# A change to a kernel

A Trainium2 kernel in raw Bass. Each change is traced through the code before it is run; then its result is given, and at the end why.

## The inputs

From the reference program:

~~~python
D_MODEL = 1024
BATCH = 1
SEQ = 256
DEPTH = 1
HEAD_DIM = 64
A_GROUPS = 4
A_WIDTH = A_GROUPS * HEAD_DIM
CHUNK = 128
B_HEADS = 6
B_WIDTH = B_HEADS * HEAD_DIM
DIL_PAIRS = ((128, 1), (512, 4), (2048, 16))
C_HEADS_PER_GROUP = 2
C_GROUPS = len(DIL_PAIRS)
C_HEADS = C_GROUPS * C_HEADS_PER_GROUP
C_WIDTH = C_HEADS * HEAD_DIM
C_DILATIONS = tuple(d for (w, d) in DIL_PAIRS for _ in range(C_HEADS_PER_GROUP))
N_OFFSETS = DIL_PAIRS[0][0] // DIL_PAIRS[0][1] + 1
MIX_WIDTH = A_WIDTH + B_WIDTH + C_WIDTH
IN_WIDTH = 2 * A_WIDTH + 3 * B_WIDTH + 3 * C_WIDTH
Q_BLOCK = 128
D_FF = 2816
CONV_WIDTH = 3
ROPE_THETA = 10000.0
EPS = 1e-6
N_MOD = 6
DEPTH_2 = 2
GRID_W = 64
N_HEADS = 16
N_KV_HEADS = 4
HEAD_DIM_2 = D_MODEL // N_HEADS
GROUP = N_HEADS // N_KV_HEADS
ATTN_QKV = N_HEADS * HEAD_DIM_2 + 2 * N_KV_HEADS * HEAD_DIM_2
GLA_HEADS = 4
GLA_DK = D_MODEL // 2 // GLA_HEADS
GLA_DV = D_MODEL // GLA_HEADS
GLA_QK = GLA_HEADS * GLA_DK
GLA_V = GLA_HEADS * GLA_DV
def setup_inputs(seed=0):
    out = dict(first_inputs(seed))
    for name, value in second_inputs(seed + 1).items():
        if name != "x":
            out[name + "_2"] = value
    return out
def setup_inputs(seed=0):
    import zlib
    import numpy as np
    out = dict(_drawn_inputs(seed))
    spreads = {}
    factors = {'g_sgu': 3.627,
     'conv_b': 2.971,
     'attn_q_norm_2': 8.0,
     'attn_k_norm_2': 6.744,
     'gla_b_gate_2': 3.091,
     'gla_out_norm_2': 3.114}
    for name, (base, spread) in spreads.items():
        noise = np.random.default_rng([zlib.crc32(name.encode()), seed]).standard_normal(out[name].shape)
        drawn = base * np.exp(spread * noise) if base else spread * noise
        out[name] = __import__('jax').numpy.asarray(drawn.astype(out[name].dtype))
    for name, factor in factors.items():
        out[name] = (out[name] * factor).astype(out[name].dtype)
    return out
~~~

## The kernel

This version passes the check below. Parts that the changes do not touch are left out, as marked.

~~~python
from contextlib import ExitStack
import numpy as np
import concourse.bass as bass
from concourse import mybir
ALU = mybir.AluOpType
ACT = mybir.ActivationFunctionType
AX = mybir.AxisListType
F32 = mybir.dt.float32
F32R = mybir.dt.float32r
P = 128
D = 1024
S = 256
# ... lines 13 to 17 left out
FF_STEPS = D_FF // S
MLP_STEPS = 4 * D // S
GLA_IN = 3104
CHUNK = KT * S
RAW_SLOTS = 4
SPLIT_SLOTS = 3
SP3 = 3 * P
ADA_BANK = 7
# ... lines 26 to 50 left out
ROWS = [
# ... lines 52 to 87 left out
    out["after"], out["twice"] = np.tile(k > q, (1, TT)), np.tile(1.0 + (k == q), (1, TT))
# ... lines 89 to 95 left out
def weight_stream():
    ada = [("ada", p, q) for p in range(2, 6) for q in range(4)]
    s = []
    for q in range(4):
        s += [("ada", p, q) for p in (1, 0) if q < 2] + [("rows_in", q)]
    for n in range(FIRST_CHUNKS, 11):
        s += [("in", n)] + [ada.pop(0) for _ in range(ADA_BESIDE[n])]
    for n in range(4):
        s += [("out", n)] + [ada.pop(0) for _ in range(ADA_BESIDE_OUT[n])]
    s += [("gate", 0), ("val", 0)] + ada
    for i in range(1, FF_STEPS + 1):
        s += [("gate", i), ("val", i)] if i < FF_STEPS else []
        s += [("down", i - 1)]
    s += [("qkv", n) for n in range(6)]
# ... lines 110 to 115 left out
            s += [("mlp_in", layer, i)] if i < MLP_STEPS else []
            s += [("mlp_out", layer, i - 1)] if i > 0 else []
    return s
STREAM = weight_stream()
LOAD_OF = {key: n for n, key in enumerate(STREAM)}
SPLITS = [key for key in STREAM if key[0] != "ada"]
# ... lines 122 to 130 stand in the diff
        s += {1: [("angles",)], 2: [("sines",)], 3: [("round", 4), ("round_low", 4)]}[q]
    s += [("rows_high", 3, 0), ("rows_high", 3, 1), ("rows_low", 3, 0), ("rows_low", 3, 1),
          ("evict", 0), ("evict", 1), ("rope", 0), ("round", 5), ("evict", 2), ("evict", 3)]
    extra = {4: [("rope", 1), ("rope", 2), ("w_sp",), ("rows", 2), ("rows", 3), ("rows", 4)],
             5: [("win_a", 0), ("win_a", 1)],
             6: [("win_a", 2), ("win_a", 3), ("stick_a", 0), ("stick_a", 1)],
             7: [("win_a", 4), ("win_a", 5), ("v_norm",), ("stick_b", 0), ("stick_b", 1), ("high_in", 9)],
             8: [("gate_mix",), ("mod", 2), ("low_in", 9), ("stick_a", 2), ("stick_a", 3), ("high_in", 10)],
             9: [("stick_a", 4), ("stick_b", 2), ("win_b",), ("stick_b", 3), ("stick_a", 5)],
             10: [("stick_b", 4), ("stick_b", 5), ("win_c", 0), ("win_c", 1), ("split", 1, 0), ("split", 1, 1),
                  ("stick_c", 0), ("win_c", 2), ("win_c", 3), ("win_d", 0), ("stick_c", 1), ("split", 1, 2),
                  ("win_c", 4), ("win_c", 5), ("win_d", 1), ("split", 1, 3), ("stick_c", 2), ("mod", 3),
                  ("win_d", 2), ("split", 1, 4), ("split", 1, 5), ("split", 1, 6), ("split", 1, 7)]}
    for n in range(FIRST_CHUNKS, 11):
        s.append(("in", n))
        s += [ada.pop(0) for _ in range(ADA_BESIDE[n])]
        s += extra.get(n, [])
    s.append(("gains", 1))
    for n in range(4):
        s += [("mod", 4)] if n == 3 else []
        s += [("project", "out", n)] + [ada.pop(0) for _ in range(ADA_BESIDE_OUT[n])]
    s += [("gains", 2), ("ada", 5, 0), ("root", 1), ("quarters", 1), ("ada", 5, 1), ("total", 1), ("ada", 5, 2),
          ("scaled", 1), ("ada", 5, 3)]
    for i in range(FF_STEPS + 1):
        s += [("ff_up", i)] if i < FF_STEPS else []
        s += [("mod", 5), ("gains", 3)] if i == 1 else []
        s += [("down", "down", i - 1)] if i > 0 else []
    s += [("add_down", "down"), ("unscaled", 3)] + [("squares", 2, n) for n in range(4)]
    s += [("qkv", 0), ("quarters", 2), ("qkv", 1, 0), ("sums",), ("qkv", 1, 1), ("k_a", 0), ("k_a", 1),
          ("qkv", 2, 0), ("r_cols", 3), ("k_b", 0), ("k_b", 1), ("q_a", 0), ("values",), ("qkv", 2, 1), ("q_a", 1),
          ("k_c",), ("q_b", 0), ("q_scale", 0), ("qkv", 3, 0), ("q_a", 2), ("att_a", 0), ("att_exps", 0),
          ("qkv", 3, 1), ("q_a", 3), ("att_a", 1), ("att_exps", 1), ("att_scale", 0), ("q_b", 1), ("q_scale", 1),
          ("qkv", 4, 0), ("att_b", 0), ("att_a", 2), ("att_exps", 2), ("q_a", 4), ("att_scale", 1), ("qkv", 4, 1), ("att_o", 0),
          ("att_y", 0), ("att_b", 1), ("q_a", 5), ("att_a", 3), ("att_exps", 3), ("att_scale", 2), ("q_b", 2), ("q_scale", 2),
          ("qkv", 5, 0), ("att_o", 1), ("att_y", 1), ("att_b", 2), ("q_a", 6), ("att_a", 4), ("att_exps", 4), ("att_scale", 3),
          ("qkv", 5, 1), ("q_a", 7), ("att_o", 2), ("att_b", 3), ("q_turn", 6), ("att_scale", 4), ("split", 4, 0), ("split", 4, 1), ("att_y", 2), ("reserve", 4), ("att_a", 5), ("att_exps", 5), ("q_b", 3), ("q_turn", 7),
# ... lines 167 to 172 left out
    for layer in range(2):
        i = 4 + 2 * layer
        if layer == 1:
            s += [("unscaled", 5)] + [("squares", 5, n) for n in range(4)]
            s += [("gla", 0), ("gla", 1, 0), ("quarters", 5), ("gla", 1, 1), ("total", 5)]
# ... lines 178 to 186 left out
            s += [("gla", 12), ("gla_in", 12), ("silu", 6), ("silu", 7), ("head_sum", 2), ("head_sum", 3),
                  ("head_root", 2), ("head_root", 3), ("down", "gla_out", 0), ("head_norm", 2), ("head_norm", 3)]
            s += [("head_gate", j) for j in range(4, 8)] + [("down", "gla_out", 1)] + [("split", 7, k) for k in range(4, 8)]
            s += [("down", "gla_out", 2), ("down", "gla_out", 3), ("add_down", "gla_out")]
        s += [("unscaled", i)] + [("squares", i, n) for n in range(4)] + [("mlp_up", layer, 0), ("quarters", i)]
        s += [("mlp_up", layer, 1, 0), ("total", i), ("mlp_act", layer, 0), ("mlp_up", layer, 1, 1)]
        for n in range(1, MLP_STEPS + 1):
# ... lines 194 to 196 left out
            s += [("down", "mlp_out", layer, n - 1)] if layer == 0 else [("down_rows", n - 1)]
# ... lines 198 to 201 left out
SUMMED = {("down",): 3, ("wo",): 4, ("mlp_out", 0): 5, ("gla_out",): 6}
X_OF_NORM = {3: 2, 4: 4, 5: 5, 6: 6}
SET_OF_NORM = {0: 0, 1: 2, 3: 3, 4: 5, 5: 6, 6: 8}
LAST_USE = {0: ("in", 10), 1: ("out", 3), 2: ("val", FF_STEPS - 1), 3: ("qkv", 5), 4: ("wo", 3),
            5: ("mlp_in", 0, MLP_STEPS - 1), 6: ("gla", 12), 7: ("gla_out", 3), 8: ("mlp_in", 1, MLP_STEPS - 1)}
FIRST_USE = {("out", 0), ("gate", 0), ("qkv", 0), ("mlp_in", 0, 0), ("mlp_in", 1, 0)}
USES = {"in": 0, "out": 1, "gate": 2, "val": 2, "qkv": 3, "gla": 6}
def build(nc, a, out, known):
    marks, banks, counts, sems = {}, {}, {}, {}
    ctx = ExitStack()
    with ctx:
        def sb(name, shape, dt=F32):
            return ctx.enter_context(nc.sbuf_tensor(name, shape, dt))
# ... lines 215 to 218 left out
        def mark(name, *event, by=1):
            counts[name] = counts.get(name, 0) + by
            assert (name, *event) not in marks, (name, event)
            marks[(name, *event)] = (name, counts[name])
            return sem(name), by
# ... lines 224 to 226 left out
        def at(*event):
            name, value = (event[0], 1) if known is None else known[0][event]
            return sem(name), value
        raw = sb("raw", [P, RAW_SLOTS, CHUNK])
        w_hi = sb("w_hi", [P, SPLIT_SLOTS, CHUNK], F32R)
        w_lo = sb("w_lo", [P, SPLIT_SLOTS, CHUNK], F32R)
        const = sb("const", [P, CONST_COLS])
        rows = sb("rows", [P, len(ROWS), P])
        cols = sb("cols", [P, N_COLS])
        mod = sb("mod", [P, 48])
        gain = sb("gain", [P, 4, KT])
        c_rep = sb("c_rep", [P, KT, 32])
        ada = sb("ada", [P, 2, D])
# ... lines 240 to 255 left out
        psum = [ctx.enter_context(nc.psum_tensor(f"psum{b}", [P, 512], F32)) for b in range(8)]
# ... lines 257 to 268 left out
        ring = {"n": 0, "last": {}, "set": range(ADA_BANK), "chunks": 0}
        def evacuated(*job):
            name = "act_read" if known is not None and ("act_read", *job) in known[0] else "dve_read"
            return at(name, *job)
        def take(pe, *job):
            if job[0] == "in":
                b = IN_BANKS[ring["chunks"] % len(IN_BANKS)]
                ring["chunks"] += 1
            else:
                b = ring["set"][ring["n"] % len(ring["set"])]
                ring["n"] += 1
            if b in ring["last"]:
                pe.wait_ge(*evacuated(*ring["last"][b]))
            ring["last"][b] = job
            banks[job] = b
            return psum[b]
        def first_sum(n, m):
            return psum[n][:, m * S:(m + 1) * S]
        def bank(*job):
            return psum[0 if known is None else known[1][job]]
# ... lines 289 to 354 left out
        def _(sp):
# ... lines 356 to 391 left out
            def load_rows(j):
                at_row = 0
                for name, n in ROWS[j].items():
                    if name in ("q_norm", "k_norm"):
                        g = a[f"attn_{name}_2"]
                        for e in range(2):
                            sp.dma_start(rows[at_row:at_row + 1, j, e * HD:(e + 1) * HD], g)\
                                .then_inc(*mark(f"rows{j}_landed", name, e, by=16))
                    else:
# ... lines 401 to 409 left out
                        sp.dma_start(rows[at_row:at_row + n, j, :], v)\
                            .then_inc(*mark(f"rows{j}_landed", name, by=16))
                    at_row += n
            def load_const(part):
                o, n = CONST_PARTS[part]
                sp.dma_start(const[:, o:o + n], a["const"][:, o:o + n]).then_inc(*mark(f"{part}_landed", 0, by=16))
            def load_positions():
                sp.dma_start(pos_i[:, :], a["positions"].broadcast_to([P, S])).then_inc(*mark("pos_landed", 0, by=16))
            def load_mixers():
                load_const("more_const")
                sp.wait_ge(*at("ada_added", 1, 2))
                sp.dma_start(w_sp_r, a["w_sp"][0].rearrange("g t s -> t g s")).then_inc(*mark("w_sp_landed", 0, by=16))
# ... lines 422 to 437 left out
            for n, key in enumerate(STREAM):
                if n in between:
                    between[n]()
                if n >= RAW_SLOTS:
# ... lines 442 to 444 left out
                    else:
                        sp.wait_ge(*at("w_lo", SPLIT_OF[old]))
# ... lines 447 to 474 left out
        def _(act):
            done = {"hi": 0}
            def weights_upto(n):
                while done["hi"] <= min(n, len(SPLITS) - 1):
# ... lines 479 to 481 left out
                    if m >= SPLIT_SLOTS:
                        act.wait_ge(*at("chunk_used", m - SPLIT_SLOTS))
# ... lines 484 to 518 left out
            def quarters(i):
# ... lines 520 to 544 left out
            def setup():
# ... lines 546 to 550 left out
            def ada_sums(p, q):
                if q == 3:
                    act.wait_ge(*at("ada_added", p, 3))
                    if p > 1:
                        act.wait_ge(*(at("job", "mod", p - 2, 3) if p < 4 else at("job", "mod", p - 2)))
                    act.activation(ada[:, p % 2, 0:512], bank("ada", p)[:, :], ACT.Copy).then_inc(*mark("act_read", "ada", p))
            def part(p, q):
                act.wait_ge(*at("ada_added", p, q))
                act.activation(ada[:, p, q * S:q * S + S], bank("ada", p, q)[:, 0:S], ACT.Copy)\
                    .then_inc(*mark("act_read", "ada", p, q))
            def turn_x():
# ... lines 562 to 571 left out
            def root(i):
# ... lines 573 to 579 left out
            def first(q):
                act.wait_ge(*at("dve_read", "mod", 0, q))
# ... lines 582 to 594 left out
            def take_in(n):
                for m in range(2):
                    job = ("in", n, m)
                    t = 2 * n + m
                    if n == IN_U:
                        act.wait_ge(*at("job", "w_sp", 0))
# ... lines 601 to 649 left out
            def ff_up(i):
# ... lines 651 to 664 left out
                for f in range(2):
                    act.wait_ge(*at("job", "val", i, f))
                    if i > 0:
                        act.wait_ge(*at("hidden_lo", "down", i - 1, f))
# ... lines 669 to 675 left out
                for f in range(2):
                    act.wait_ge(*at("ff_product", i, f))
                    if i >= 2 and f == 0:
                        act.wait_ge(*at("chunk_used", SPLIT_OF[("down", i - 2)]))
                    act.activation(a_hi[:, 2 * (i % 2) + f, :], ff_v[:, f, :], ACT.Copy)\
                        .then_inc(*mark("hidden_hi", "down", i, f))
            def down(*key):
# ... lines 683 to 686 left out
            def qkv(n, m=0):
# ... lines 688 to 813 left out
            def finish():
                act.wait_ge(*at("w_lo", len(SPLITS) - 1))
# ... lines 816 to 836 left out
            steps = {"setup": setup, "ada": ada_sums, "turn_x": turn_x, "sines": sines, "root": root, "round": round_first, "part": part, "evict": evict, "first": first, "scaled": scaled,
                     "split": split, "silu": silu, "unscaled": unscaled,
                     "squares": squares, "quarters": quarters, "total": total, "in": take_in, "high_in": high_in, "v_norm": v_norm,
                     "stick_a": stick_a, "stick_b": stick_b, "win_a": win_a, "win_b": win_b, "win_c": win_c,
                     "project": project, "heads_out": heads_out, "ff_up": ff_up, "down": down, "qkv": qkv, "q_a": q_a,
# ... lines 842 to 844 left out
            for step in schedule():
                if step[0] in steps:
                    steps[step[0]](*step[1:])
        @block.vector
        def _(dve):
            done = {"lo": 0}
            def weights_lo_upto(n):
                while done["lo"] <= min(n, len(SPLITS) - 1):
# ... lines 853 to 857 left out
                    if key[0] == "rows_in":
                        low, full, high = banded(w_lo, m % SPLIT_SLOTS), banded_raw(r % RAW_SLOTS), banded(w_hi, m % SPLIT_SLOTS)
# ... lines 860 to 862 left out
                        dve.tensor_tensor(w_lo[:, m % SPLIT_SLOTS, QK:CHUNK], raw[:, r % RAW_SLOTS, QK:CHUNK],
                                          w_hi[:, m % SPLIT_SLOTS, QK:CHUNK].bitcast(F32), ALU.subtract).then_inc(*mark("w_lo", m))
                    else:
                        dve.tensor_tensor(chunk(w_lo, m % SPLIT_SLOTS, key), chunk_raw(r % RAW_SLOTS, key),
                                          chunk(w_hi, m % SPLIT_SLOTS, key).bitcast(F32), ALU.subtract)\
                            .then_inc(*mark("w_lo", m))
# ... lines 869 to 871 left out
            def take_in(n):
# ... lines 873 to 876 left out
            def down(*key):
# ... lines 878 to 880 left out
            def qkv(n, m=0):
                if n == 0:
                    dve.wait_ge(*at("late_const_landed", 0))
                if m == (1 if n == 3 else 0):
                    ahead(("qkv", n))
# ... lines 886 to 924 left out
                                             op0=ALU.mult, op1=ALU.mult).then_inc(*mark("r_eps", 0))
                    dve.wait_ge(*at("r_eps", 0))
                    dve.reciprocal(r_eps[:, TT:2 * TT], r_eps[:, 0:TT]).then_inc(*mark("r_eps", 1))
            def columns(j):
                dve.wait_ge(*at("job", "rows", j))
                o = COL_AT[next(iter(ROWS[j]))]
# ... lines 931 to 936 stand in the diff
                for j in range(1, 4, 2):
                    dve.wait_ge(*at("job", "x", j))
                    dve.tensor_copy(x_t[:, 2 * j:2 * j + 2, :], bank("x", j)[:, :].rearrange("p (k s) -> p k s", k=2))\
                        .then_inc(*mark("dve_read", "x", j))
                    for k in (2 * j, 2 * j + 1):
                        same(("x_new", 0, k), ("dve_read", "x", j))
            def angles():
# ... lines 944 to 954 left out
                for j, part in enumerate(TWO_PI):
                    dve.wait_ge(*at("reduce", 3 + j))
                    dve.scalar_tensor_tensor(out=angle[:, 4, :], in0=angle[:, 5, :], scalar=-part,
# ... lines 958 to 967 left out
            def mask_w_sp():
                dve.wait_ge(*at("more_const_landed", 0))
                for g in range(4):
                    dve.wait_ge(*at("job", "w_sp", 0))
                    dve.tensor_tensor(w_sp_t[:, g, :], bank("w_sp", 0)[:, g * P:(g + 1) * P], cst("upto"), ALU.mult)\
                        .then_inc(*(mark("dve_read", "w_sp", 0) if g == 3 else mark("w_sp_masked", g)))
            def modulation(p, q=None):
                if q is not None:
                    dve.wait_ge(*at("job", "mod", p, q))
                    o = KT * p + 2 * q
                    groups = bank("mod", p, q)[:, 0:S:32].rearrange("p (b g) -> p b g", g=4)
                    dve.tensor_reduce(mod[:, o:o + 2], groups, AX.X, ALU.add).then_inc(*mark("mod_summed", p, q))
                    dve.wait_ge(*at("mod_summed", p, q))
                    dve.wait_ge(*at("cols", 1))
                    dve.tensor_tensor(mod[:, o:o + 2], mod[:, o:o + 2], col("b_ada", o, 2), ALU.add)\
                        .then_inc(*mark("dve_read", "mod", p, q))
                    return
                dve.wait_ge(*at("job", "mod", p))
                sums = mod[:, KT * p:KT * p + KT].rearrange("p (h b) -> p b h", h=2)
                bias = col("b_ada", KT * p, KT).rearrange("p (h b) -> p b h", h=2)
                groups = bank("mod", p)[:, 0:512:32].rearrange("p (b k h) -> p b h k", k=2, h=2)
                dve.tensor_reduce(sums, groups, AX.X, ALU.add).then_inc(*mark("mod_summed", p))
                dve.wait_ge(*at("mod_summed", p))
                dve.tensor_tensor(sums, sums, bias, ALU.add).then_inc(*mark("dve_read", "mod", p))
            def gains(n, q=0):
                if n == 0:
                    dve.wait_ge(*at("dve_read", "mod", 1, q))
                    k = slice(2 * q, 2 * q + 2)
                    dve.scalar_tensor_tensor(out=gain[:, 0, k], in0=mod[:, KT + 2 * q:KT + 2 * q + 2], scalar=1.0,
                                             in1=col("g_mix", 2 * q, 2), op0=ALU.add, op1=ALU.mult)\
                        .then_inc(*mark("gains", 0, q))
                elif n == 1:
                    dve.wait_ge(*at("dve_read", "mod", 2))
                    dve.tensor_scalar(gain[:, 2, :], mod[:, 16:24], 1.0, None, ALU.add).then_inc(*mark("gains", 1))
                elif n == 2:
                    dve.wait_ge(*at("dve_read", "mod", 4))
                    dve.scalar_tensor_tensor(out=gain[:, 1, :], in0=mod[:, 32:40], scalar=1.0,
                                             in1=col("g_ffn", 0, KT), op0=ALU.add, op1=ALU.mult)\
                        .then_inc(*mark("gains", 2))
                else:
                    dve.wait_ge(*at("dve_read", "mod", 5))
                    dve.tensor_scalar(gain[:, 3, :], mod[:, 40:48], 1.0, None, ALU.add).then_inc(*mark("gains", 3))
                    dve.wait_ge(*at("gains", 3))
# ... lines 1011 to 1013 left out
            def quarter_normed(i, q):
                dve.wait_ge(*at("rstd", i))
                dve.wait_ge(*at("gains", i, q))
                for k in (2 * q, 2 * q + 1):
                    normed(i, k)
            def round_half(q):
                r, m = LOAD_OF[("rows_in", q)], SPLIT_OF[("rows_in", q)]
                dve.wait_ge(*landed(r))
                if m >= SPLIT_SLOTS:
                    dve.wait_ge(*at("chunk_used", m - SPLIT_SLOTS))
                dve.tensor_copy(banded(w_hi, m % SPLIT_SLOTS)[:, :, :, 1, :], banded_raw(r % RAW_SLOTS)[:, :, :, 1, :])\
# ... lines 1025 to 1029 left out
            def low_of_scaled(i, k):
                dve.wait_ge(*at("high", SET_OF_NORM[i], k))
                dve.scalar_tensor_tensor(out=h_lo[:, k, :], in0=y_t[:, k, :], scalar=mod[:, 24 * i + k:24 * i + k + 1],
# ... lines 1033 to 1037 left out
            def scaled(i):
                dve.wait_ge(*at("rstd", i))
                dve.wait_ge(*at("gains", 2 * i))
# ... lines 1041 to 1150 left out
            def project(kind, n):
                i = NEXT_NORM[kind]
                ahead((kind, n), 2 if n >= 2 else 1)
                for m in range(2):
                    k = 2 * n + m
                    dve.wait_ge(*at("job", kind, n, m))
                    if kind == "out":
                        if k == 0:
                            dve.wait_ge(*at("gains", 1))
# ... lines 1160 to 1197 left out
            def mlp_act(layer, i):
                if (layer, i) == (0, 1):
                    dve.memset(ada[:, 0, :], 0.0).then_inc(*mark("w_gate_zero", 0))
# ... lines 1201 to 1265 left out
            def k_a(t):
                dve.wait_ge(*at("job", "qkv", K_CHUNK, t))
                dve.wait_ge(*at("rstd_both", 3))
                dve.tensor_tensor(k_x[:, t, :], bank("qkv", K_CHUNK, t)[:, 0:S], rstd_x[:, :], ALU.mult)\
                    .then_inc(*mark("dve_read", "qkv", K_CHUNK, t))
                same(("k_scaled", t), ("dve_read", "qkv", K_CHUNK, t))
# ... lines 1272 to 1395 left out
            def finish():
                dve.wait_ge(*at("g_last_landed", 0))
                for t in range(TT):
# ... lines 1399 to 1401 left out
                        if half == 0:
                            dve.tensor_scalar(small[:, 68 + t:69 + t], small[:, 64 + t:65 + t], 1.0 / D, EPS, ALU.mult, ALU.add)\
                                .then_inc(*mark("last_bias", t))
                        dve.tensor_tensor(weighted[:, t, r], sum_rows(t, half)[:, :], g_last[:, r], ALU.mult)\
                            .then_inc(*mark("weighted", t, half))
                    dve.wait_ge(*at("weighted", t, 1))
# ... lines 1408 to 1414 stand in the diff
                     "unscaled": unscaled, "sums": sums, "r_cols": r_cols, "rescale": rescale, "heads_out": heads_out,
                     "project": project, "ff_up": ff_up, "mlp_act": mlp_act, "add_down": add_down, "q_b": q_b, "q_turn": q_turn,
                     "k_a": k_a, "k_b": k_b, "k_c": k_c, "att_a": att_a, "att_scale": att_scale,
                     "att_y": att_y, "gla_in": gla_in, "gate": gate, "keys": keys, "mix": mix,
                     "mixed": mixed, "head_norm": head_norm, "head_gate": head_gate, "down_rows": down_rows, "finish": finish}
            for step in schedule():
                if step[0] in steps:
                    steps[step[0]](*step[1:])
        @block.tensor
        def _(pe):
# ... lines 1425 to 1429 left out
            def weights(key):
# ... lines 1431 to 1434 left out
                return n % SPLIT_SLOTS
            def low_weights(key):
                pe.wait_ge(*at("w_lo", SPLIT_OF[key]))
            def used(key, event):
                same(("chunk_used", SPLIT_OF[key]), event)
            def high_by_both(dst, high, both, start):
                pe.matmul(dst, high, both[0], start=start, stop=False, skip_group_check=True)
                return pe.matmul(dst, high, both[1], start=False, stop=False, skip_group_check=True)
            def both_by_high(dst, both, high, start):
                pe.matmul(dst, both[0], high, start=start, stop=False, skip_group_check=True)
                return pe.matmul(dst, both[1], high, start=False, stop=False, skip_group_check=True)
            def crossed(dst, left, right, stop):
                return pe.matmul(dst, left, right, start=False, stop=stop, skip_group_check=True)
            def feature_tile(idx, key, m, midway=None):
# ... lines 1449 to 1456 left out
                for k in range(KT):
                    ins = crossed(dst, wview(w_lo, slot, KT)[:, k, m * P:m * P + P], h_hi[:, k, :], k == KT - 1)
                ins.then_inc(*mark("job", *key, m))
            def token_tile(idx, key, t):
# ... lines 1461 to 1467 left out
                for k in range(KT):
                    ins = crossed(dst, h_hi[:, k, rows_t], wview(w_lo, slot, KT)[:, k, :], k == KT - 1)
                ins.then_inc(*mark("job", *key, t))
            def project_chunk(idx, key, tile=feature_tile, n=2):
                if key in FIRST_USE and tile is feature_tile and n == 2:
# ... lines 1473 to 1480 left out
                    for m in range(n):
                        for k in range(KT):
                            ins = crossed(dst[m], wview(w_lo, slot, KT)[:, k, m * P:m * P + P], h_hi[:, k, :], k == KT - 1)
                        ins.then_inc(*mark("job", *key, m))
                else:
                    for m in range(n):
                        tile(idx, key, m)
                used(key, ("job", *key, n - 1))
            def turn_rows(j):
                n = sum(ROWS[j].values())
                last = list(ROWS[j])[-1]
# ... lines 1492 to 1497 stand in the diff
            def turn_x():
                pe.wait_ge(*at("x_landed", 0))
                for j in range(4):
                    dst = take(pe, "x", j)
                    for kk in range(2):
                        for t in range(TT):
# ... lines 1504 to 1507 left out
            def turn_w_sp():
                pe.wait_ge(*at("w_sp_landed", 0))
                dst = take(pe, "w_sp", 0)
                for g in range(4):
                    ins = pe.transpose(dst[:, g * P:(g + 1) * P], w_sp_r[:, g, :], cst("ident"))
                ins.then_inc(*mark("job", "w_sp", 0))
            def ada_step(p, q):
                r = LOAD_OF[("ada", p, q)]
                dst = psum[ADA_BANK]
                if q == 0:
                    if ADA_BANK in ring["last"]:
                        pe.wait_ge(*evacuated(*ring["last"][ADA_BANK]))
                    ring["last"][ADA_BANK] = ("ada", p)
                    banks[("ada", p)] = ADA_BANK
                pe.wait_ge(*landed(r))
                src = wview(raw, r % RAW_SLOTS, 2)
                for kk in range(2):
                    for half in range(2):
                        g = 32 * (2 * kk + half)
                        ins = pe.matmul(dst[g:g + 32, :], c_rep[:, 2 * q + kk, :], src[:, kk, 512 * half:512 * half + 512],
                                        start=(q == 0), stop=(q == 3), skip_group_check=True)
                ins.then_inc(*mark("ada_added", p, q))
            def part(p, q):
                r = None if q >= 2 else LOAD_OF[("ada", p, q)]
                dst = psum[ADA_BANK]
                if ADA_BANK in ring["last"]:
                    pe.wait_ge(*evacuated(*ring["last"][ADA_BANK]))
                else:
                    pe.wait_ge(*at("c_act", 0))
                ring["last"][ADA_BANK] = ("ada", p, q)
                banks[("ada", p, q)] = ADA_BANK
                pe.wait_ge(*(at(f"early{p}{q}_landed", 0) if q >= 2 else landed(r)))
                src = early_home(p, q) if q >= 2 else wview(raw, r % RAW_SLOTS, KT)
                for j in range(2):
                    for g in range(4):
                        ins = pe.matmul(dst[32 * g:32 * g + 32, 0:S], c_rep[:, 4 * j + g, :], src[:, 4 * j + g, :], start=(j == 0),
                                        stop=(j == 1), skip_group_check=True)
                ins.then_inc(*mark("ada_added", p, q))
            def modulation(p, q=None):
                job = ("mod", p) if q is None else ("mod", p, q)
                pe.wait_ge(*at("act_read", "ada", *job[1:]))
                dst = take(pe, *job)
                first, n = (0, 4) if q is None else (q * S, 2)
                for b in range(n):
                    ins = pe.transpose(dst[:, b * P:(b + 1) * P], ada[:, p % 2, first + b * P:first + (b + 1) * P], cst("ident"))
                ins.then_inc(*mark("job", *job))
            def rows_high(q, j, half=None):
                slot, k = weights(("rows_in", q)), 2 * q + j
                if k == 0:
                    ring["set"] = range(FIRST_CHUNKS, ADA_BANK)
                operand(0, k)
                for n in range(FIRST_CHUNKS) if half is None else (2 * half, 2 * half + 1):
                    if k == 0:
                        if n in ring["last"]:
                            pe.wait_ge(*evacuated(*ring["last"][n]))
                        ring["last"][n] = ("in", n, 1)
# ... lines 1564 to 1566 left out
            def rows_low(q, half):
# ... lines 1568 to 1570 left out
                for n in (2 * half, 2 * half + 1):
                    for j in range(2):
                        for m in range(2):
                            ins = crossed(first_sum(n, m), row_tile(w_lo, slot, j, n, m), h_hi[:, 2 * q + j, :],
# ... lines 1575 to 1577 left out
                if half == 1:
                    if q < 3:
                        ins.then_inc(*mark("added", *key))
                    else:
                        ring["set"] = range(FIRST_CHUNKS - 1, ADA_BANK)
                    used(key, ("added", *key) if q < 3 else ("job", "in", FIRST_CHUNKS - 1, 1))
            def take_in(n):
                project_chunk(0, ("in", n), token_tile if n >= IN_V else feature_tile)
            def gate_mix():
                pe.wait_ge(*at("v_normed", 0))
                pe.wait_ge(*at("dve_read", "w_sp", 0))
                for m in range(2):
                    dst = take(pe, "gated", m)
                    for g in range(2):
                        for t in range(TT):
                            f = (2 * m + g) * HD
                            ins = pe.matmul(dst[64 * g:64 * g + 64, t * P:t * P + P], v_nrm[:, t, f:f + HD],
                                            w_sp_t[:, 2 * m + g, :], start=True, stop=True, skip_group_check=True)
                    ins.then_inc(*mark("job", "gated", m))
            def stick_a(h):
# ... lines 1598 to 1602 left out
                for e in range(2):
                    half = slice(HD * e, HD * e + HD)
                    pe.matmul(dst[e][:, 0:S], k[half, 0:P], q[half, :], start=True, stop=False, skip_group_check=True)
                for e in range(2):
                    half = slice(HD * e, HD * e + HD)
                    pe.matmul(dst[e][:, S:SP3], k[half, P:S], q[half, P:S], start=False, stop=False, skip_group_check=True)\
                        .then_inc(*mark("job", "stick", h + e))
            def stick_b(h):
# ... lines 1611 to 1614 left out
                pe.matmul(dst[:, 0:S], cst("tail"), s[:, 0:S], start=False, stop=False, skip_group_check=True)
                pe.matmul(dst[:, P:S], cst("tail_all"), s[:, S:SP3], start=False, stop=False, skip_group_check=True)
                pe.matmul(dst[:, S:SP3], cst("tail"), s[:, S:SP3], start=False, stop=True, skip_group_check=True)\
                    .then_inc(*mark("stick_tail", h))
            def values_out(dst, m, column, probs):
                for t in range(TT):
                    for e in range(2):
                        c = column + (2 * m + e) * HD
                        prob = probs[e][:, 0:S] if t == 0 else probs[e][:, S:SP3]
                        ins = pe.matmul(dst[HD * e:HD * e + HD, t * P:S], vals[:, t, c:c + HD], prob, start=(t == 0),
                                        stop=(t == 1), skip_group_check=True)
# ... lines 1626 to 1631 left out
            def win_a(h):
# ... lines 1633 to 1638 left out
                for e in range(2):
                    half = slice(HD * e, HD * e + HD)
                    pe.matmul(dst[e][:, P:SP3], q[half, P:S], k[half, :], start=True, stop=True, skip_group_check=True)
                for e in range(2):
                    half = slice(HD * e, HD * e + HD)
                    pe.matmul(dst[e][:, 0:P], q[half, 0:P], k[half, 0:P], start=True, stop=True, skip_group_check=True)\
# ... lines 1645 to 1693 left out
            def down(*key):
                i = key[-1]
                last = i == {"down": FF_STEPS, "mlp_out": MLP_STEPS, "gla_out": 4}[key[0]] - 1
# ... lines 1697 to 1710 left out
                def high_part(k):
                    b = 4 + k // 2
                    if i == 0 and k % 2 == 0 and b in ring["last"]:
                        pe.wait_ge(*evacuated(*ring["last"][b]))
# ... lines 1715 to 1735 left out
            def down_rows(i):
                key, last = ("mlp_out", 1, i), i == MLP_STEPS - 1
# ... lines 1738 to 1768 left out
            def x_into_sums():
                pe.wait_ge(*at("x_new", 6, KT - 1))
                for t in range(TT):
                    for half in range(2):
                        b = 4 + 2 * t + half
                        if b in ring["last"]:
                            pe.wait_ge(*evacuated(*ring["last"][b]))
# ... lines 1776 to 1780 left out
            def heads_out(q, half):
# ... lines 1782 to 1785 left out
                def high_part(o):
                    b = 4 + o // 2
                    first = q < 2 and half == 0 and o % 2 == 0
                    if first and b in ring["last"]:
                        pe.wait_ge(*evacuated(*ring["last"][b]))
# ... lines 1791 to 1814 left out
            def add_down(*key):
                for b in range(4, 8):
                    ring["last"][b] = ("acc", *key, b)
                ring["set"], ring["n"] = range(8), 0
            def qkv(n, m=None):
                if n == 0:
                    pe.wait_ge(*at("late_const_landed", 0))
                if m is None:
                    project_chunk(3, ("qkv", n))
                    return
                (token_tile if n == V_CHUNK else feature_tile)(3, ("qkv", n), m)
                if m == 1:
                    used(("qkv", n), ("job", "qkv", n, 1))
            def still_free(b, *job):
                pe.wait_ge(*evacuated(*ring["last"][b]))
                ring["last"][b] = job
                banks[job] = b
                return psum[b]
            def quarters(i):
                dst = still_free(7, "quarter", i) if i in (4, 6) else take(pe, "quarter", i)
                for r in range(2):
                    for n in range(2 if i == 2 else 1):
                        if n == 1:
                            pe.wait_ge(*at("gain_squares", 0))
                        for g in range(4):
                            k = 4 * r + g
                            pe.wait_ge(*at("square", i, k))
                            ins = pe.matmul(dst[32 * g:32 * g + 32, n * S:(n + 1) * S],
                                            c_rep[:, k, :] if n == 1 else cst("ones")[:, 0:32], work[:, k, :],
                                            start=(r == 0 and n == 0), stop=(r == 1), skip_group_check=True)
                ins.then_inc(*mark("job", "quarter", i))
            def sums():
                pe.wait_ge(*at("act_read", "quarter", 2))
                dst = take(pe, "sum", 2)
                for n in range(2):
                    ins = pe.matmul(dst[:, n * S:(n + 1) * S], cst("ones"), work[:, n, :], start=True, stop=True,
                                    skip_group_check=True)
# ... lines 1852 to 1867 left out
            def q_b(c):
                dst = take(pe, "q_mean", c)
                for e in range(2):
                    t = 2 * c + e
                    pe.wait_ge(*at("act_read", "qkv", 2 + t // 2, t % 2))
                    for n in range(TT):
                        ins = pe.matmul(dst[:, 4 * n + 2 * e:4 * n + 2 * e + 2], q_sq[:, e, n * P:n * P + P],
                                        cst("head_pick"), start=True, stop=True, skip_group_check=True)
# ... lines 1876 to 1880 left out
            def att_a(t):
# ... lines 1882 to 1884 left out
                for n in range(2):
                    half = slice(HD * n, HD * n + HD)
                    for q in range(TT):
                        ins = pe.matmul(dst[n][:, q * S:(q + 1) * S], aq[half, t, q * P:q * P + P], ak[half, t // 4, :],
                                        start=True, stop=True, skip_group_check=True)
# ... lines 1890 to 1899 left out
            def att_o(t):
                pe.wait_ge(*at("act_read", "att_t", t, 1))
                pe.wait_ge(*at("act_read", "qkv", V_CHUNK, 1))
                dst = take(pe, "att_o", t)
                for n in range(2):
                    g = 2 * (t // 4) + n
                    for k in range(TT):
                        ins = pe.matmul(dst[HD * n:HD * n + HD, 0:S], v2[:, k, g * HD:g * HD + HD],
                                        att_pt[:, 2 * (t % 2) + n, k, :], start=(k == 0), stop=(k == TT - 1),
                                        skip_group_check=True)
# ... lines 1910 to 1919 left out
            def logits(pair_of):
# ... lines 1921 to 1925 left out
                for n in range(2):
                    for e, h in enumerate(heads):
                        r = slice(32 * h, 32 * h + 32)
                        ins = pe.matmul(dst[e][:, n * S:(n + 1) * S], w_gate[r, n, h * P:h * P + P], z_t[r, 0, :],
                                        start=True, stop=True, skip_group_check=True)
                        if n == 1:
                            ins.then_inc(*mark("job", "logit", h))
            def mix(h):
                pe.wait_ge(*at("across", h, 1, 1))
                fwd = take(pe, "pair_fwd", h)
                for c, k, q in ((0, ke[:, h, 0, 0:P], qe[:, h, 0, 0:P]), (1, gk[:, h, 0:P], gq[:, h, 0:P]),
                                (2, gk[:, h, P:S], gq[:, h, P:S]), (3, ke[:, h, 0, P:S], qe[:, h, 0, P:S])):
                    ins = pe.matmul(fwd[:, c * P:c * P + P], k, q, start=True, stop=True, skip_group_check=True)
                ins.then_inc(*mark("job", "pair_fwd", h))
                bwd = take(pe, "pair_bwd", h)
                for t in range(TT):
                    ins = pe.matmul(bwd[:, t * P:t * P + P], ke[:, h, 1, t * P:t * P + P],
                                    qe[:, h, 1, t * P:t * P + P], start=True, stop=True, skip_group_check=True)
# ... lines 1944 to 1950 left out
                        ins = pe.matmul(dst[:, 0:S], gv[:, t, h * S + m * P:h * S + m * P + P],
                                        pair[:, h % 2, t, :], start=(t == 0), stop=(t == TT - 1))
                    ins.then_inc(*mark("job", "gla_o", h, m))
            def head_sum(h):
                dst = take(pe, "gla_sum", h)[:, 0:S]
                for m in range(2):
# ... lines 1957 to 1963 stand in the diff
                     "gate_mix": gate_mix, "stick_a": stick_a, "stick_b": stick_b, "stick_c": stick_c,
                     "win_a": win_a, "win_c": win_c, "win_d": win_d, "project": project, "ff_up": ff_up,
                     "mlp_up": mlp_up, "down": down, "reserve": reserve, "heads_out": heads_out, "add_down": add_down,
                     "qkv": qkv, "q_b": q_b, "k_b": k_b,
                     "sums": sums, "quarters": quarters, "total": total, "r_cols": r_cols, "att_a": att_a, "att_b": att_b, "att_o": att_o,
                     "gla": gla, "logits": logits, "mix": mix, "mixed": mixed, "head_sum": head_sum,
                     "down_rows": down_rows, "x_rows": x_into_sums}
            for step in schedule():
                if step[0] in steps:
                    steps[step[0]](*step[1:])
    return marks, banks
_INS = ['x', 'c', 'positions', 'w_ada', 'b_ada', 'g_mix', 'w_in', 'g_sgu', 'w_sp', 'b_sp', 'w_out', 'g_ffn', 'w_up',
# ... lines 1976 to 1978 left out
def kernel(**inputs):
# ... lines 1980 to 1984 left out
    for _ in range(2):
# ... lines 1986 to 1992 left out
~~~

## The check

Each version is built for the chip and then run in the instruction-level simulator with its race detector on. The run must end, and the outputs must be finite and agree with the reference within bounds. A version can fail by a data race, a semaphore race, a deadlock, NaN or inf, wrong values, a read of memory that it has not written, or a refusal by the build. The simulator fills memory that was never written with NaN and refuses most reads of bytes that still belong to an earlier tile. The race detector takes semaphore waits and drains, with what follows from them, as order. Queue order serves between TensorE's matmuls and transposes, except in the row-tile case below; on another engine it does not order a compute instruction's write after an earlier compute instruction's read, whatever the distance. It also counts as data races, when nothing orders them, two engines on one PSUM bank and 32-partition quadrant, reads included; two matmuls from different row tiles of one tiling mode into one bank and quadrant; and two Pool instructions in which different Q7 cores both read or both write the same 16 partitions, the cores being counted from each operand's start partition. A wait on an engine's compute instruction covers its earlier compute instructions. Most reads of SBUF or PSUM bytes last written under another tensor's name are refused, padding included.

## Change 1, to the kernel above

~~~diff
--- before.py
+++ after.py
@@ -122,9 +122,10 @@
 SPLIT_OF = {key: n for n, key in enumerate(SPLITS)}
 def schedule():
     ada = [("ada", p, q) for p in range(2, 6) for q in range(4)]
-    s = [("setup",), ("turn_x",), ("root", 0), ("part", 1, 0), ("quarters", 0), ("rows", 1), ("mod", 1, 0), ("gains", 0, 0),
+    s = [("warm", 0, 22), ("setup",), ("turn_x",), ("root", 0), ("part", 1, 0), ("quarters", 0), ("rows", 1), ("mod", 1, 0), ("gains", 0, 0),
          ("total", 0), ("part", 0, 0), ("normed", 0, 0), ("mod", 0, 0), ("round", 0), ("first", 0), ("round_low", 0)]
     for q in range(1, 4):
+        s += [("warm", 1, 8)] if q == 1 else []
         s += [("part", 1, q), ("rows_high", q - 1, 0), ("part", 0, q), ("mod", 1, q), ("gains", 0, q), ("normed", 0, q),
               ("rows_high", q - 1, 1, 0), ("mod", 0, q), ("rows_high", q - 1, 1, 1), ("round", q), ("first", q), ("rows_low", q - 1, 0), ("rows_low", q - 1, 1),
               ("round_low", q)]
@@ -931,6 +932,9 @@
                 n = sum(ROWS[j].values())
                 dve.tensor_copy(cols[:, o:o + n], bank("rows", j)[:, 0:n]).then_inc(*mark("dve_read", "rows", j))
                 same(("cols", j), ("dve_read", "rows", j))
+            def warm(i, n):
+                if i == 0:
+                    dve.memset(w_lo[:, SPLIT_SLOTS - 1, 0:S + P].bitcast(F32), 0.0).then_inc(*mark("warm_zero", 0))
             def setup():
                 columns(0)
             def turn_x():
@@ -1408,7 +1412,7 @@
                     dve.wait_ge(*at("last_rstd", t))
                     dve.tensor_scalar(y_rows[:, t, 512:D], weighted[:, t, 512:D], small[:, 72 + t:73 + t], None, ALU.mult)\
                         .then_inc(*mark("y_right", t))
-            steps = {"setup": setup, "rows": columns, "angles": angles, "w_sp": mask_w_sp, "in": take_in, "down": down, "qkv": qkv,
+            steps = {"warm": warm, "setup": setup, "rows": columns, "angles": angles, "w_sp": mask_w_sp, "in": take_in, "down": down, "qkv": qkv,
                      "gla": gla, "mlp_up": mlp_up, "mod": modulation, "gains": gains, "normed": quarter_normed, "turn_x": turn_x, "round": lambda n: round_half(n) if n < FIRST_CHUNKS else None, "round_low": round_low, "low_in": low_in, "first": first, "scaled": scaled, "rope": rope,
                      "v_norm": v_norm, "gate_mix": gate_mix, "stick_a": stick_a, "stick_b": stick_b,
                      "stick_c": stick_c, "win_a": win_a, "win_b": win_b, "win_d": win_d, "split": split,
@@ -1492,6 +1496,12 @@
                 pe.wait_ge(*(at(f"rows{j}_landed", last, 1) if last == "k_norm" else at(f"rows{j}_landed", last)))
                 pe.transpose(take(pe, "rows", j)[:, 0:n], rows[0:n, j, :], cst("ident")[0:n, 0:n])\
                     .then_inc(*mark("job", "rows", j))
+            def warm(i, n):
+                pe.wait_ge(*at("warm_zero", 0))
+                zeros = w_lo[:, SPLIT_SLOTS - 1, 0:S + P]
+                for _ in range(n):
+                    pe.matmul(psum[ADA_BANK - 1][:, S:2 * S], zeros[:, 0:P], zeros[:, P:P + S], start=True, stop=True,
+                              skip_group_check=True)
             def setup():
                 pe.wait_ge(*at("const_landed", 0))
                 turn_rows(0)
@@ -1957,7 +1967,7 @@
                     pe.wait_ge(*at("gla_square", h, m))
                     ins = pe.matmul(dst, cst("ones"), gla_sq[:, 2 * (h % 2) + m, :], start=(m == 0), stop=(m == 1))
                 ins.then_inc(*mark("job", "gla_sum", h))
-            steps = {"setup": setup, "rows": turn_rows, "turn_x": turn_x, "w_sp": turn_w_sp, "ada": ada_step, "part": part, "rows_high": rows_high,
+            steps = {"warm": warm, "setup": setup, "rows": turn_rows, "turn_x": turn_x, "w_sp": turn_w_sp, "ada": ada_step, "part": part, "rows_high": rows_high,
                      "rows_low": rows_low,
                      "mod": modulation,
                      "in": take_in,
~~~

### Trace

**1. The hunks.**
- Schedule: `("warm", 0, 22)` goes before `("setup",)`, and `("warm", 1, 8)` before `("part", 1, 1)`.
- DVE `warm`: for `i == 0`, one memset of `w_lo[:, 2, 0:384]` through an F32 view; new semaphore `warm_zero`, by 1.
- DVE `steps`: adds `"warm"`.
- PE `warm`: waits `warm_zero`, issues `n` matmuls that read `w_lo[:, 2, 0:384]` as F32R and write `psum[6][:, 256:512]`; no mark, no `take`, no update of `ring`.
- PE `steps`: adds `"warm"`. The ACT table is unchanged, and `if step[0] in steps` skips the new step there.

**2. The semaphore.** `mark("warm_zero", 0)` is called once, so `counts` gives value 1 and the assert on duplicates holds. PE waits `>= 1` at warm 0 and again at warm 1. One increment exists, so no other can meet the wait. The memset is DVE's first step and has no wait before it, so no cycle can form.

**3. Shapes and operands.** `S + P = 384 <= CHUNK`. The stationary operand is `[128, 128]`, the moving one `[128, 256]`, the output 256 fp32 columns at bytes 1024 to 2047 of bank 6, inside one bank. Both operands are F32R SBUF slices, the type that `crossed` already takes from `w_lo`. The memset writes all 384 columns under the name `w_lo`, and the wait puts it before the first read, so no unwritten byte is read. One form is new: `w_lo` written through `.bitcast(F32)` and then read as F32R. The Trainium skill does not say whether the build accepts this; the point stays open.

**4. Who writes slot 2 of `w_lo` next?** `SPLITS` drops the ada keys, so it begins `rows_in` 0, 1, 2, 3 with m = 0, 1, 2, 3 and slots 0, 1, 2, 0. Slot 2 is first written for m = 2, `("rows_in", 2)`. That write is on DVE: `low, full, high = banded(w_lo, m % SPLIT_SLOTS), ...` in `weights_lo_upto`, or `round_low(2)`, whose body is left out. The printed guard on a slot is `if m >= SPLIT_SLOTS: wait chunk_used`, and 2 >= 3 is false, so the slot guard gives no order against the warm reads. Any order must come from other waits.

**5. Do other waits order the reads before that write?** DVE steps in order for q = 1: `mod(1,1)`, `gains`, `normed`, `mod(0,1)`, `round(1)`, `first(1)`, `round_low(1)`, `angles`. `modulation(1, 1)` opens with `dve.wait_ge(*at("job", "mod", p, q))`. PE order is warm 1, `part(1,1)`, `rows_high(0,0)`, `part(0,1)`, `mod(1,1)`. The mark sits on a transpose issued after all 30 warm matmuls, and the check counts a wait on a compute instruction as covering that engine's earlier compute instructions. Every DVE step from `mod(1,1)` on therefore follows the warm reads, `round_low(2)` included. Before that point the DVE steps are `warm` (the memset), `setup`, `turn_x`, `root`-free `rows`, `mod`, `gains`, `normed`, `round 0`, `first 0`, `round_low 0`. The low half for m = 2 reads `w_hi` slot 2, which `round_half(2)` fills only at `("round", 2)`, later than `mod(1,1)` and `mod(1,2)` on DVE. The write-after-read on slot 2 is closed by the `job mod 1 1` wait, and so is the write after the memset, through `warm_zero`.

**6. Who holds bank 6?** `take` is run by hand with `ring["set"] = range(7)` and n from 0:
- `rows 0`: n = 0, bank 0.
- `x 0..3`: n = 1..4, banks 1..4.
- `quarter 0`: n = 5, bank 5.
- `rows 1`: n = 6, bank 6.
- `mod 1 0`: n = 7, bank 0.
- `total 0`: body left out; with one take n = 8, bank 1.
- `mod 0 0`: n = 9, bank 2 (bank 1 if `total` takes none).

`part` uses bank 7 directly. PE `root` is not in the table. Bank 6 belongs to `("rows", 1)` between the two warm steps.

**7. Warm 0 against bank 6.** These 22 matmuls are PE's first instructions. The transpose of `rows 1` comes later in the same queue. The Trainium skill, "TensorE: Matmul & The Clock Gate", states that matmuls start and end in program order. The transpose uses `rows[0:n]` from partition 0, possibly another tiling mode; the check's row-tile rule needs two different row tiles of one mode, and warm uses the whole array. DVE's read of bank 6 waits `job rows 1`, which covers warm 0. No conflict arises here.

**8. Warm 1 against DVE's read of bank 6.** `columns(1)` runs `dve.tensor_copy(cols[...], bank("rows", j)[:, 0:n])` over all 128 partitions. Warm 1 writes other columns of the same bank, which would still count as a conflict: the Trainium skill, "PSUM — Partial Sum Buffer", warns that disjoint columns of one bank and quadrant collide. Warm 1 waits only `warm_zero`. Has PE earlier waited on a DVE instruction at or after that copy? The printed PE waits on DVE or ACT before warm 1, apart from `warm_zero` and `c_act`, both earlier than `columns(1)`:
- `mod(1,0)` waits `act_read ada 1 0` and `evacuated("rows", 0)`, a DVE copy earlier than `columns(1)`.
- `part(0,0)` waits `evacuated("ada", 1, 0)`, an ACT copy.
- `mod(0,0)` waits `act_read ada 0 0`, and `evacuated` of `x 1` (DVE `turn_x`, earlier than `columns(1)`) or `x 0` (ACT).
- `quarters(0)` waits `square`, before the `rows 1` transpose exists.

**9. Through ACT?** ACT order before `part(0,0)`: `setup`, `turn_x`, `root 0`, `part 1 0`, `quarters 0`, `total 0`. ACT `part` waits only `ada_added`. The first printed ACT wait on a late DVE mark is in `first(0)`: `at("dve_read", "mod", 0, q)`. PE meets the product of `first(0)` only at `operand(0, k)` in `rows_high(0, 0)`, which comes after warm 1. The bodies of `quarters` and `total` on ACT and `total` on PE are left out. They compute the norm of x; the printed schedule gives them no consumer of `cols 1`, whose printed readers are DVE `modulation` and `gains`. On the printed lines, the copy out of bank 6 and the 8 matmuls are unordered.

**10. Values and later users of bank 6.** The copy reads columns `0:n` with n <= 128, warm writes 256:512, so data are not overwritten. `start=True` clears the bank's bits, but no accumulation is open in bank 6: `rows_high` uses banks `0..FIRST_CHUNKS-1` and starts after warm 1. A later `take` of bank 6 waits `evacuated("rows", 1)` and follows warm 1 in the queue; its reader waits on a later PE mark. Nothing reads the zeros as a result.

**11. Weighing.** Semaphore, shapes, unwritten reads and the slot 2 reuse close on printed lines. The F32 write to an F32R tensor might be refused at build, which would come first, but no printed line shows that. The finding that rests on printed lines is step 8: warm 1 bypasses `take`, so it lacks the `evacuated("rows", 1)` wait, and PE writes bank 6 with no order against DVE's copy from it. The detector judges by order, so this holds on every schedule unless an omitted `total` body supplies a chain. The forecast is a PSUM bank conflict reported as a data race.

Verdict before the run: it fails with a data race (chance of passing: 14 in 100).

### Result

The version failed with a data race.

~~~text
PsumBankConflict: PSUM bank conflict (core 0): PE WRITE(psum6) and the earlier DVE READ(psum6) both use PSUM bank 6, partitions 0-31, and nothing orders them: the earlier instruction is DVE instruction #5 and engine PE is only synchronized with DVE instructions through #4.
Prior Instruction I-2049 : DVE TensorCopy wait:S[job]>=7 out=[dt.float32@cols_set+8:[[302, 128], [1, 74]]] in=[dt.float32@psum6_set:[[512, 128], [1, 74]]]  update:S[dve_read]++1
Current Instruction I-4355 :  PE Matmult wait:S[warm_zero]>=1 out=[dt.float32@psum6_set+256:[[512, 128], [1, 256]]] in=[dt.float32r@w_lo_set+4224:[[6144, 128], [1, 256]], dt.float32r@w_lo_set+4096:[[6144, 128], [1, 128]]] start_tensor_calc=True stop_tensor_calc=True tile_size=(128, 128) tile_position=(0, 0) 
~~~

## Trying a fix

Step 8 found this fault. DVE instruction #5, reading 74 columns of psum6 after job>=7, is the `columns(1)` copy; the matmul at psum6+256 is warm 1, synchronized only through #4. The repair must make warm 1 wait for the holder in `ring["last"]`, as `take` does.

~~~diff
--- before.py
+++ after.py
@@ -1499,4 +1499,6 @@
             def warm(i, n):
                 pe.wait_ge(*at("warm_zero", 0))
+                if ADA_BANK - 1 in ring["last"]:
+                    pe.wait_ge(*evacuated(*ring["last"][ADA_BANK - 1]))
                 zeros = w_lo[:, SPLIT_SLOTS - 1, 0:S + P]
                 for _ in range(n):
~~~

At warm 0 bank 6 has no holder, so no wait is added; at warm 1 the holder is `("rows", 1)`, and the wait covers DVE #5. That copy needs only PE's earlier `rows 1` transpose, so no cycle forms. Later takers of bank 6 follow in queue order. The remaining risk is a hidden conflict over `w_lo` slot 2 in left-out code, such as where `early_home` lies; it looks small. Chance of passing: 88 in 100.

The patched version passed the check.

The pass confirms that the wait on `evacuated("rows", 1)` orders warm 1 after DVE #5 and closes no cycle; it settles nothing about a chip. The forecast's "needs only" is too narrow: DVE's queue also puts `turn_x` first, with its `dve.wait_ge(*at("job", "x", j))`, and those PE marks are earlier too. No conflict over slot 2 showed. The patch cures the fault, keeps all 30 matmuls and adds just the missing order.

## Why change 1 failed

The rule comes from the check: two engines on one PSUM bank and 32-partition quadrant need order, whatever the columns. Before the change, later users of bank 6 were held back by `evacuated(*ring["last"][b])`.

The Trainium skill, "PSUM — Partial Sum Buffer", states that such accesses raise `PSUM_COLLISION` and mostly corrupt the read, so a chip would report it where the two overlap in time (not run).

The trace in hindsight. Step 8 decided it, on step 6's count giving bank 6 to `("rows", 1)`. Step 9 rested on the left-out `quarters` and `total` bodies; the message settles it, with PE synchronized with DVE only through #4 and the copy at #5. Step 3's doubt is settled for the build: `float32r` reads after the F32 memset were accepted. Steps 4 and 5 rested partly on the left-out `round_low` and `weights_lo_upto` lines; the patched version keeps the same slot 2 reads and raised no race there. Step 6's bank for `mod 0 0` depended on the left-out `total` and did not affect bank 6.

To carry over. When dummy or warm-up matmuls write a fixed PSUM bank outside the kernel's bank ring, count the ring by hand to find the bank's holder at that point, and check that PE waits for that holder's evacuation; using other columns of the bank gives no safety.
